# A change to a kernel

A Trainium2 kernel in raw Bass. Each change is traced through the code before it is run; then its result is given, and at the end why.

## The inputs

From the reference program:

~~~python
D_MODEL = 1024
BATCH = 1
SEQ = 256
DEPTH = 1
N_MEM = 256
HEAD_DIM = 64
N_GMLP_GROUPS = 6
N_FOX_HEADS = 6
N_MEM_HEADS = 4
D_GMLP = N_GMLP_GROUPS * HEAD_DIM
D_FOX = N_FOX_HEADS * HEAD_DIM
D_MEMQ = N_MEM_HEADS * HEAD_DIM
D_MIX = D_GMLP + D_FOX + D_MEMQ
D_IN = 2 * D_GMLP + 3 * D_FOX + N_FOX_HEADS + D_MEMQ
CHUNK = 128
Q_BLOCK = 128
D_FF = 4 * D_MODEL
RMS_EPS = 1e-6
NEG_INF = -1e30
DEPTH_2 = 2
N_MIXERS = 2
A_HEADS = 16
A_KV_HEADS = 2
A_HEAD_DIM = 64
WINDOW = 128
BLOCK = 128
NUM_BUCKETS = 32
MAX_DISTANCE = 128
B_HEADS = 16
Q_LORA = 256
KV_LORA = 128
QK_NOPE = 64
QK_ROPE = 32
V_DIM = 64
ROPE_BASE = 10000.0
D_FF_2 = 2816
EPS = 1e-6
NEG = -1e30
N_A_LAYERS = (DEPTH_2 + 1) // 2
N_B_LAYERS = DEPTH_2 // 2
A_IN_COLS = (A_HEADS + 2 * A_KV_HEADS) * A_HEAD_DIM
B_IN_COLS = Q_LORA + KV_LORA + QK_ROPE
_drawn_inputs = setup_inputs
def setup_inputs(seed=0):
    out = dict(first_inputs(seed))
    for name, value in second_inputs(seed + 1).items():
        if name != "x":
            out[name + "_2"] = value
    return out
def setup_inputs(seed=0):
    import zlib
    import numpy as np
    out = dict(_drawn_inputs(seed))
    spreads = {}
    factors = {'norm_mem': 8.0,
     'gmlp_v_norm': 3.056,
     'ffn_norm1_2': 3.314,
     'mix_norm_2': 3.024,
     'ffn_norm2_2': 3.421,
     'a_q_gain_2': 8.0,
     'a_k_gain_2': 8.0,
     'a_sinks_2': 4.31,
     'b_q_norm_2': 8.0,
     'b_kv_norm_2': 5.047,
     'b_q_gain_2': 8.0,
     'b_k_gain_2': 8.0}
    for name, (base, spread) in spreads.items():
        noise = np.random.default_rng([zlib.crc32(name.encode()), seed]).standard_normal(out[name].shape)
        drawn = base * np.exp(spread * noise) if base else spread * noise
        out[name] = __import__('jax').numpy.asarray(drawn.astype(out[name].dtype))
    for name, factor in factors.items():
        out[name] = (out[name] * factor).astype(out[name].dtype)
    return out
~~~

## The kernel

This version passes the check below. Parts that the changes do not touch are left out, as marked.

~~~python
import math
from contextlib import ExitStack
import concourse.bass as bass
from concourse import mybir
F32 = mybir.dt.float32
F32R = mybir.dt.float32r
I32 = mybir.dt.int32
ALU = mybir.AluOpType
ACT = mybir.ActivationFunctionType
AX = mybir.AxisListType
P = 128
TT = 2
TOK = TT * P
# ... lines 14 to 22 left out
def build(nc, i, out):
# ... lines 24 to 83 left out
    with ExitStack() as ctx:
# ... lines 85 to 105 left out
        ident = sb("ident", [P, P])
        tri = sb("tri", [P, 3 * P])
# ... lines 108 to 113 left out
        ps = ctx.enter_context(nc.psum_tensor("ps", [P, 8, 512], F32))
# ... lines 115 to 138 left out
        x_ready = sem("x_ready")
# ... lines 140 to 163 left out
        def load(b, source=None, turn=0):
            if b >= RAW:
                nc.sync.wait_ge(lo_ready, b - RAW + 1 + RAW * turn)
            source = blocks[b] if source is None else source
            nc.sync.dma_start(view(raw, b % RAW, shape(b)), source).then_inc(landed[b % RAW], 16)
# ... lines 169 to 177 left out
                nc.scalar.wait_ge(block_used, max(b - RING + 1, min(b - 1, 2)) + RAW * turn)
            nc.scalar.wait_ge(landed[b % RAW], 16 * (b // RAW + 1) + 16 * turn)
            n = size(b)
            nc.scalar.copy(w_hi[:, place(b), 0:n], raw[:, b % RAW, 0:n]).then_inc(hi_ready, 1)
        def split_block(b, turn=0):
            if b >= NB:
                return
            nc.vector.wait_ge(hi_ready, b + 1 + RAW * turn)
            n = size(b)
            nc.vector.tensor_tensor(w_lo[:, place(b), 0:n], raw[:, b % RAW, 0:n],
                                    w_hi[:, place(b), 0:n].bitcast(F32), ALU.subtract).then_inc(lo_ready, 1)
        QUARTERS = 4
        def split_quarter(b, quarter):
            if quarter == 0:
                nc.vector.wait_ge(hi_ready, b + 1)
            n = size(b) // QUARTERS
            cols = slice(quarter * n, (quarter + 1) * n)
            last = nc.vector.tensor_tensor(w_lo[:, place(b), cols], raw[:, b % RAW, cols],
# ... lines 196 to 201 stand in the diff
            return nc.tensor.matmul(to, still[1], moving[0], start=False, stop=stop, skip_group_check=True)
        def tokens(k):
            return h_hi[:, k, :], h_lo[:, k, :]
        def features_out(b, to, turn=0, wait_h=None, of=tokens):
            nc.tensor.wait_ge(lo_ready, b + 1 + RAW * turn)
            hi, lo = parts(b)
            k_n, cols = shape(b)
            for f in range(cols // P):
                for k in range(k_n):
                    if wait_h is not None and f == 0 and k % 2 == 0:
                        nc.tensor.wait_ge(h_lo_ready, wait_h + k // 2 + 1)
                    last = product(to(f), (hi[:, k, f * P:(f + 1) * P], lo[:, k, f * P:(f + 1) * P]),
                                   of(k), k == 0, k == k_n - 1)
            last.then_inc(block_used, 1)
        def wide_features_out(b, bank, turn=0, wait_h=None):
            nc.tensor.wait_ge(lo_ready, b + 1 + RAW * turn)
            hi, lo = parts(b)
            for f in range(2):
                for k in range(KD):
                    if wait_h is not None and f == 0 and k % 2 == 0:
                        nc.tensor.wait_ge(h_lo_ready, wait_h + k // 2 + 1)
                    nc.tensor.matmul(ps[:, bank + f, :], hi[:, k, f * P:(f + 1) * P], h_both[:, k, :, :].rearrange("p a b -> p (a b)"),
                                     start=k == 0, stop=False, skip_group_check=True)
                    last = nc.tensor.matmul(ps[:, bank + f, 0:TOK], lo[:, k, f * P:(f + 1) * P], h_both[:, k, 0, :],
                                            start=False, stop=k == KD - 1, skip_group_check=True)
            last.then_inc(block_used, 1)
        def sum_halves(to, bank):
            return nc.vector.tensor_reduce(to.rearrange("p (f t) -> p f t", f=2),
                                           ps[:, bank:bank + 2, :].rearrange("p f (h t) -> p f t h", h=2), AX.X, ALU.add)
        def tokens_out(b, to, turn=0, wait_h=None, h0=0, wait_k=None, half_done=None, before=None, half_count=1, of=tokens):
# ... lines 232 to 235 left out
            for t in order:
                if before and t == order[1]:
                    before()
                for c in range(0, cols, 512):
                    w = min(512, cols - c)
                    for k in range(k_n):
# ... lines 242 to 245 left out
                        last = product(to(t, c, w), [part[:, t * P:(t + 1) * P] for part in of(h0 + k)],
# ... lines 247 to 250 left out
        def tokens_half(b, half, bank, wait_h=None):
# ... lines 252 to 254 left out
            for t in range(TT):
                for k in range(k_n):
# ... lines 257 to 259 left out
                    last = product(ps[:, bank + t, 0:cols], [part[:, t * P:(t + 1) * P] for part in tokens(h)], (hi[:, k, :], lo[:, k, :]),
                                   h == 0, h == KD - 1)
            last.then_inc(block_used, 1)
        def y_bank(r, t):
            return (6, 0)[t] if STAGES[r][0] == "M" else 4 + 2 * t
        def turn_bank(n):
            return 2 if n in (2, 5, 8) else 0
# ... lines 267 to 272 left out
        def tile_squares(n, t, source):
            junk_free()
            squares["h"] += 1
            nc.scalar.activation(junk, source[:, t, :], ACT.Square,
                                 accum_out=sums[:, 2 * n + t:2 * n + t + 1]).then_inc(sumsq_ready, 1)
        def norm_scalar_sums(n, source, ready):
            for t in range(TT):
                ready(nc.scalar, t)
                tile_squares(n, t, source)
        def rsqrt_pool(to, sums_of, count, done, eps=EPS, negate=False):
            n = sums_of.shape[1]
            pool_then(nc.gpsimd.tensor_scalar(to, sums_of, 1.0 / count, eps, ALU.mult, ALU.add))
            last = nc.gpsimd.tensor_tensor(to, to, halves[:, 0:n], ALU.pow)
            if negate:
                pool_then(last)
                last = nc.gpsimd.tensor_scalar(to, to, -1.0, None, ALU.mult)
# ... lines 289 to 298 left out
                rsqrt_pool(rstd[:, c:c + 1], sums[:, c:c + 1], D, y_rstd)
        def norm_vector_diag(n):
            for t in range(TT):
                c = 2 * n + t
                nc.vector.wait_ge(norm_rstd, c + 1)
                if t == 0:
                    if n:
                        nc.vector.wait_ge(h_psum, 4 * n)
                    else:
                        nc.vector.wait_ge(tables_ready, 1)
                nc.vector.tensor_scalar(diag[:, t, :], ident[:, :], rstd[:, c:c + 1], None, ALU.mult).then_inc(diag_ready, 1)
        def norm_tensor_turn(n, source):
            for t in range(TT):
                nc.tensor.wait_ge(diag_ready, 2 * n + t + 1)
                for k in range(KD):
                    col = (k % 2) * TOK + t * P
                    last = nc.tensor.matmul(ps[:, k // 2, col:col + P], source[:, t, k * P:(k + 1) * P], diag[:, t, :],
                                            start=True, stop=True, skip_group_check=True)
                    if t == TT - 1 and k % 2:
# ... lines 318 to 332 stand in the diff
        row_diag_ready = sem("row_diag_ready")
        row_psum = sem("row_psum")
        row_ready = sem("row_ready")
        row = sb("row", [P, TOK])
        y_scale = sb("y_scale", [P, TT])
        row_of_both = row[:, :].unsqueeze(1).to_broadcast([P, 2, TOK])
        def row_vector_diag(n):
            for t in range(TT):
                nc.vector.wait_ge(norm_rstd, 2 * n + t + 1)
                nc.vector.tensor_scalar(y_scale[:, t:t + 1], token_scale(n, t), 0.5, None, ALU.mult)
                last = nc.vector.tensor_scalar(diag[:, t, :], ident[:, :], token_scale(n, t), None, ALU.mult)
            last.then_inc(row_diag_ready, 1)
        def row_tensor(n):
            nc.tensor.wait_ge(row_diag_ready, FEED[n] + 1)
            for t in range(TT):
                last = nc.tensor.matmul(ps[:, 4, t * P:(t + 1) * P], tri[:, 2 * P:3 * P], diag[:, t, :], start=True, stop=True, skip_group_check=True)
            last.then_inc(row_psum, 1)
        def row_vector_copy(n):
            nc.vector.wait_ge(row_psum, FEED[n] + 1)
            nc.vector.tensor_copy(row[:, :], ps[:, 4, 0:TOK]).then_inc(row_ready, 1)
            nc.vector.wait_ge(row_ready, FEED[n] + 1)
        def times_row(to, source):
            return nc.vector.tensor_tensor(to.rearrange("p (f t) -> p f t", f=2), source.rearrange("p (f t) -> p f t", f=2),
# ... lines 356 to 363 left out
        def norm_scalar_round(n):
            for j in range(4):
                nc.scalar.wait_ge(h_psum, 4 * n + j + 1)
                for half in range(2):
                    k = 2 * j + half
                    last = nc.scalar.activation(norm_home(n, k)[0], ps[:, turn_bank(n) + j, half * TOK:(half + 1) * TOK], ACT.Copy, scale=norm_gain(n, k))
                last.then_inc(h_hi_ready, 1)
        def norm_vector_split(n):
            for j in range(4):
                nc.vector.wait_ge(h_hi_ready, 4 * n + j + 1)
                for half in range(2):
                    k = 2 * j + half
                    home_hi, home_lo = norm_home(n, k)
                    last = nc.vector.scalar_tensor_tensor(home_lo, ps[:, turn_bank(n) + j, half * TOK:(half + 1) * TOK], norm_gain(n, k),
                                                          home_hi.bitcast(F32), ALU.mult, ALU.subtract)
                last.then_inc(h_lo_ready, 1)
        def y_block(r):
            return [first["out"] + 3, first["F0"] + 2 * I0 - 1,
                    first.get("F1", 0) + 3 * I1 - 1, first.get("a_out", 0) + 3, first.get("F2", 0) + 3 * I1 - 1,
                    first.get("F3", 0) + 3 * I1 - 1, first.get("b_out", 0) + 3, first.get("F4", 0) + 3 * I1 - 1][r]
# ... lines 384 to 388 left out
        def add_scaled(r, scale):
            for t in range(TT):
                for half in range(2):
# ... lines 392 to 396 left out
                    nc.vector.scalar_tensor_tensor(x[:, t, cols], ps[:, y_bank(r, t) + half, :], y_scale[:, t:t + 1] if scale is None else scale,
                                                   x[:, t, cols], ALU.mult, ALU.add).then_inc(x_ready, 1)
        def add_normed_scalar(r, m):
            for t in range(TT):
# ... lines 401 to 403 left out
                nc.scalar.activation(junk, ps[:, y_bank(r, t):y_bank(r, t) + 2, :].rearrange("p b c -> p (b c)"), ACT.Square,
                                     accum_out=sums[:, 32 + 2 * m + t:33 + 2 * m + t]).then_inc(y_sumsq, 1)
        def add_normed_vector(r, m):
            nc.vector.wait_ge(post_gain_landed, 16 * (m + 1))
            for t in range(TT):
                nc.vector.wait_ge(y_sumsq, 2 * m + t + 1)
                dve_then(nc.vector.tensor_tensor(xn[:, t, :], ps[:, y_bank(r, t):y_bank(r, t) + 2, :].rearrange("p b c -> p (b c)"),
# ... lines 411 to 413 left out
                for half in range(2):
                    cols = slice(512 * half, 512 * half + 512)
                    nc.vector.scalar_tensor_tensor(x[:, t, cols], xn[:, t, cols], rstd[:, c:c + 1], x[:, t, cols],
                                                   ALU.mult, ALU.add).then_inc(x_ready, 1)
# ... lines 418 to 438 left out
        o_psum = sem("o_psum")
        o_hi_ready = sem("o_hi_ready")
        o_lo_ready = sem("o_lo_ready")
        class Head:
# ... lines 443 to 450 left out
            def weights(self, t):
                at = t * P if self.causal else t * TOK
                return self.prob[:, at:at + self.keys(t)]
        def scores_tensor(pair):
            e = pair[0].e
            if e >= 2:
                nc.tensor.wait_ge(negmax_ready, e)
            for h in pair:
                if h.wait_tensor:
                    h.wait_tensor()
            for t in range(TT):
                n = pair[0].keys(t)
                for h in pair:
                    last = nc.tensor.matmul(ps[:, h.e % 2, t * TOK:t * TOK + n], h.q(t), h.k(n), start=True, stop=True, skip_group_check=True)
                    if t == TT - 1:
                        last.then_inc(scores_psum, 1)
        def turn_tensor(pair):
            e = pair[0].e
            if e >= 2:
                nc.tensor.wait_ge(turned_ready, e)
            for h in pair:
                nc.tensor.wait_ge(prob_ready, h.e + 1)
# ... lines 473 to 479 stand in the diff
            n = e // 2
            nc.tensor.wait_ge(turned_ready, e + 2)
            if n >= 2:
                nc.tensor.wait_ge(o_lo_ready, n - 1)
            for s in range(TT):
                q0 = s * P if pair[0].causal else 0
                for h in pair:
                    last = nc.tensor.matmul(ps[h.row:h.row + HD, 4 + n % 2, q0:TOK], h.v(s), prob_t[:, h.e % 2, s * TOK:(s + 1) * TOK - q0],
                                            start=s == 0, stop=s == TT - 1, skip_group_check=True)
                    if s == TT - 1:
# ... lines 490 to 498 stand in the diff
                    between(n)
                if 2 <= n < len(pairs) + 2:
                    turn_tensor(pairs[n - 2])
                if n >= 3:
                    values_tensor(pairs[n - 3])
                if after:
                    after(n)
        def out_rows(r, b, tile, t, begin, end):
            nc.tensor.wait_ge(lo_ready, b + 1)
            hi, lo = parts(b)
            still = h_hi[:, tile, t * P:(t + 1) * P], h_lo[:, tile, t * P:(t + 1) * P]
            for half in range(2):
                cols = slice(half * 512, (half + 1) * 512)
                last = product(ps[:, y_bank(r, t) + half, :], still, (hi[:, tile % 2, cols], lo[:, tile % 2, cols]), begin, end)
                if end and (t, half) in ((0, 1), (1, 0)):
                    last.then_inc(y_tile, 1)
            return last
        def exp_scalar(h):
            e = h.e
            nc.scalar.wait_ge(negmax_ready, e + 1)
            for t in range(TT):
                last = nc.scalar.activation(h.weights(t), h.weights(t), ACT.Exp, scale=-1.0, bias=nmx[:, e % 4, t:t + 1],
# ... lines 521 to 534 left out
        def attention_scalar(heads, between=None):
            pairs = pairs_of(heads)
            for n in range(len(pairs) + 3):
                if between:
                    between(n)
# ... lines 540 to 547 left out
        def max_vector(h):
# ... lines 549 to 554 left out
            for t in range(TT):
                n = h.keys(t)
                last = nc.vector.tensor_tensor_reduce(h.weights(t), ps[:, e % 2, t * TOK:t * TOK + n],
# ... lines 558 to 560 left out
        def prob_vector(pair):
# ... lines 562 to 567 left out
            for h in pair:
                for t in range(TT):
                    last = nc.vector.tensor_scalar(h.weights(t), h.weights(t), rden[:, h.e % 4, t:t + 1], None, ALU.mult)
# ... lines 571 to 576 left out
        def attention_vector(heads, between=None):
            pairs = pairs_of(heads)
            for n in range(len(pairs) + 4):
                if between:
                    between(n)
# ... lines 582 to 596 left out
        ws = carve(5388, G, P)
        oa = carve(5388, TT, 384)
# ... lines 599 to 634 left out
        PROJ = [(km, first["kv"], 4, True), (vm, first["kv"] + 1, 5, False), (uv[:, :, 384:768], I_V, 6, False),
# ... lines 636 to 649 left out
        heads_m1 = [head_mem(h) for h in range(HM)] + [head_fox(h) for h in range(H1)]
        NBK, AH = 32, 16
# ... lines 652 to 692 left out
        def bias_tensor(c):
# ... lines 694 to 696 left out
            for half in range(2):
                to, marks = ps[:, 2 * (c % 2) + half, :], hot[c % 2][:, half * 512:(half + 1) * 512]
                nc.tensor.matmul(to, table_hi, marks, start=True, stop=False, skip_group_check=True)
                last = nc.tensor.matmul(to, table_lo, marks, start=False, stop=True, skip_group_check=True)
# ... lines 701 to 744 left out
        E_A = len(heads_m1)
        A_TURN_BANK = [0, 1, 2, 6, 7]
# ... lines 747 to 759 left out
        heads_a = [head_a(h) for h in range(AH)]
        BH, QK = 16, 96
        qb = carve(0, TT, BH * QK)
        kvb = carve(3072, TT, BH * P)
        qk_t = arena[0:QK, 7168:8192].rearrange("p (b c) -> p b c", b=2)
# ... lines 765 to 767 left out
        cn = arena[:, 9932:10700].rearrange("p (t c) -> p t c", t=TT)
        kc = scratch[:, :].rearrange("p (t h d) -> p t h d", t=TT, h=BH)
# ... lines 770 to 778 left out
        qb_col, kb_col = keep[0:QK, 512:513], keep[0:QK, 513:514]
# ... lines 780 to 808 left out
        kc_ready = sem("kc_ready")
        qk_psum = sem("qk_psum")
        qk_out = sem("qk_out")
        E_B = E_A + AH
        def head_b(h):
            def wait_tensor():
                nc.tensor.wait_ge(qk_out, h + 1)
            return Head(E_B + h, lambda t: qk_t[:, h % 2, t * P:(t + 1) * P], lambda n: qk_t[:, h % 2, TOK:TOK + n],
                        lambda s: kvb[:, s, h * P + HD:(h + 1) * P], lambda t: causal[:, 2 * P - t * P:3 * P],
                        lambda t: minus_rs_q[:, q_at(t, h):q_at(t, h) + 1], h // 2, (h % 2) * HD, prob_causal,
                        wait_tensor=wait_tensor, wait_vector={0: lambda: nc.vector.wait_ge(qk_rstd, 3), EARLY: lambda: nc.vector.wait_ge(qk_rstd, 4)}.get(h))
        heads_b = [head_b(h) for h in range(BH)]
        def turn_qk_tensor(h):
            if h >= BH:
                return
            if h >= 2:
                nc.tensor.wait_ge(qk_out, h - 1)
            if h == EARLY_KEYS:
                nc.tensor.wait_ge(kc_ready, 2 * TT)
# ... lines 828 to 835 stand in the diff
                return
            nc.scalar.wait_ge(qk_psum, h + 1)
            if h >= 2:
                nc.scalar.wait_ge(scores_psum, E_B + h - 1)
            nc.scalar.activation(qk_t[:, h % 2, 0:TOK], ps[0:QK, 6 + h % 2, 0:TOK], ACT.Copy, scale=qb_col)
            nc.scalar.activation(qk_t[:, h % 2, TOK:2 * TOK], ps[0:QK, 6 + h % 2, TOK:2 * TOK], ACT.Copy, scale=kb_col).then_inc(qk_out, 1)
        def rope_queries(engine, then, tiles, h0, h1, buffers, done):
            for t in tiles:
                q = qb[:, t, :].rearrange("p (h d) -> p h d", h=BH)
                q1, q2 = q[:, h0:h1, HD:HD + 16], q[:, h0:h1, HD + 16:QK]
                a, b = buffers
                def turn(name):
                    return rot[name][:, t, :].unsqueeze(1).to_broadcast([P, h1 - h0, 16])
                engine.tensor_tensor(a, q1, turn("q1s"), ALU.mult)
                engine.tensor_tensor(b, q2, turn("q2s"), ALU.mult)
                engine.tensor_tensor(q1, q1, turn("q1c"), ALU.mult)
                then(engine.tensor_tensor(q2, q2, turn("q2c"), ALU.mult))
                engine.tensor_tensor(q1, q1, b, ALU.subtract)
# ... lines 854 to 866 left out
        def hidden_bank(bank):
            return lambda f: ps[:, bank, f * TOK:(f + 1) * TOK]
# ... lines 869 to 1011 left out
        def _(pool):
            pool_then(nc.gpsimd.memset(ident[:, :], 1.0))
            pool_then(nc.gpsimd.affine_select(out=ident[:, :], in_=ident[:, :], compare_op=ALU.is_equal, fill=0.0,
                                              base=0, pattern=[[-1, P]], channel_multiplier=1))
            pool_then(nc.gpsimd.memset(tri[:, 0:P], 0.0))
            pool_then(nc.gpsimd.memset(tri[:, P:3 * P], 1.0))
            pool_then(nc.gpsimd.affine_select(out=tri[:, P:2 * P], in_=tri[:, P:2 * P], compare_op=ALU.is_ge, fill=0.0,
# ... lines 1019 to 1033 left out
            nc.gpsimd.affine_select(out=ws, in_=ws, compare_op=ALU.is_ge, fill=0.0,
# ... lines 1035 to 1057 left out
            if "MA" in STAGES:
                pool.wait_ge(x_ready, 4)
# ... lines 1060 to 1082 left out
            if "MB" in STAGES:
# ... lines 1084 to 1087 left out
                pool.wait_ge(x_ready, 16)
# ... lines 1089 to 1095 left out
                for t in range(TT):
                    pool.wait_ge(k_sums, t + 1)
                    rsqrt_pool(rs_k[:, t * BH:(t + 1) * BH], ss_k[:, t * BH:(t + 1) * BH], QK, qk_rstd)
# ... lines 1099 to 1106 left out
                rsqrt_pool(minus_rs_q[:, early], ss_q[:, early], 1, qk_rstd, eps=QK * EPS, negate=True)
                pool.wait_ge(q_sums, 2)
                late = slice(TT * EARLY, TT * BH)
                rsqrt_pool(minus_rs_q[:, late], ss_q[:, late], 1, qk_rstd, eps=QK * EPS, negate=True)
# ... lines 1111 to 1116 left out
        def _(sp):
# ... lines 1118 to 1120 left out
            for source in gain_sources:
                n = source.shape[0] * KD
                sp.dma_start(gain_rows[row:row + n, :], source.rearrange("a (k p) -> (a k) p", p=P)).then_inc(gain_landed, 16)
# ... lines 1124 to 1141 left out
            sp.dma_start(gq, i["b_q_gain_2"][0:1, :].to_broadcast([P, QK])).then_inc(pos_landed, 16)
            sp.dma_start(gk, i["b_k_gain_2"][0:1, :].to_broadcast([P, QK])).then_inc(pos_landed, 16)
            load(3)
            sp.dma_start(ws, i["gmlp_w_s"][0].rearrange("g t s -> t g s")).then_inc(small_landed, 16)
# ... lines 1146 to 1152 left out
            if "F0" in STAGES:
                relu_steps(sp, relu_load)
                load(b_down(I0 - 1))
                sp.wait_ge(x_ready, 4)
# ... lines 1157 to 1174 left out
            for t in range(TT):
                sp.wait_ge(x_ready, x_halves(len(STAGES) - 1, t, 1))
# ... lines 1177 to 1179 left out
        def _(scalar):
# ... lines 1181 to 1188 left out
            def project_out(p):
                to, b, bank, _ = PROJ[p]
                halves_of = p in PROJ_HALVES
                scalar.wait_ge(block_used, b + (2 if halves_of else 1))
                n = to.shape[2]
                source = ps[:, bank:bank + 2, 0:n] if halves_of else ps[:, bank, :].rearrange("p (a b) -> p a b", a=2)[:, :, 0:n]
                nc.scalar.copy(to, source).then_inc(proj_out, 1)
# ... lines 1196 to 1249 left out
            attention_scalar(heads_m1, gated_round)
# ... lines 1251 to 1253 left out
            def norm_scalar(n, r, late):
                scalar.wait_ge(x_ready, x_halves(r, 0, 1))
                tile_squares(n, 0, x)
                norm_scalar_round(n)
                scalar.wait_ge(x_ready, x_halves(r, 1, 1))
# ... lines 1259 to 1272 left out
            if "MA" in STAGES:
                norm_scalar(4, 2, late_block("F1"))
                def turned_a(p):
# ... lines 1276 to 1279 left out
                    to = qt_a[:, 2 * p - 2:2 * p, :] if p else kt_a[:, :, :]
                    nc.scalar.activation(to, ps[:, A_TURN_BANK[p], :].rearrange("p (k t) -> p k t", k=2), ACT.Copy,
# ... lines 1282 to 1289 left out
                for p in range(5):
                    b = first["a_in"] + p
                    scalar.wait_ge(block_used, b + 1)
                    to = qa[:, :, 256 * p - 256:256 * p] if p else kva
                    if p == 0:
                        scalar.wait_ge(norm_rstd, 10)
                    for t in range(TT):
                        last = nc.scalar.activation(to[:, t, :], ps[:, 4 + p % 4, 256 * t:256 * t + 256], ACT.Copy, scale=token_scale(4, t))
# ... lines 1298 to 1314 left out
                attention_scalar(heads_a, late_turned)
# ... lines 1316 to 1320 left out
            if "MB" in STAGES:
# ... lines 1322 to 1324 left out
                for p, (kinds, c0, w) in enumerate(((((2, 256, 384), (4, 384, 416)), 256, 160), (((0, 0, 256),), 0, 256))):
                    b = first["b_in"] + p
                    scalar.wait_ge(block_used, b + 1)
                    bank = ps[:, 4 + p, :].rearrange("p (t c) -> p t c", t=TT)
                    if p == 0:
                        scalar.wait_ge(norm_rstd, 16)
                    for t in range(TT):
                        last = nc.scalar.activation(cb[:, t, c0:c0 + w], bank[:, t, 0:w], ACT.Copy, scale=token_scale(7, t))
                    last.then_inc(c_out, 1)
                    for at, begin, end in kinds:
                        for t in range(TT):
# ... lines 1336 to 1338 left out
                            nc.scalar.activation(junk[:, begin:end], bank[:, t, begin - c0:end - c0], ACT.Square, scale=token_scale(7, t),
# ... lines 1340 to 1348 left out
                bank = ps[:, 0:4, :].rearrange("p b c -> p (b c)")
                nc.scalar.copy(kvb[:, 0, :], bank).then_inc(up_scalar, 1)
                nc.scalar.activation(kc[:, 0, :, 0:HD], heads_of(bank), ACT.Square).then_inc(k_squares, 1)
# ... lines 1352 to 1355 left out
                nc.scalar.activation(kc[:, 1, :, 0:HD], heads_of(kvb[:, 1, :]), ACT.Square).then_inc(k_squares, 1)
                for t in range(TT):
# ... lines 1358 to 1361 left out
                    bank = ps[:, 2 + 2 * t:4 + 2 * t, :].rearrange("p b c -> p (b c)")
                    nc.scalar.copy(qb[:, t, 0:1024], bank).then_inc(up_scalar, 1)
                    nc.scalar.activation(q_sq[t][:, 0:1024], bank, ACT.Square).then_inc(q_squares, 1)
                scalar.wait_ge(block_used, up + 3)
                nc.scalar.copy(qb[:, :, 1024:1536], ps[:, 0:2, :]).then_inc(up_scalar, 1)
# ... lines 1367 to 1375 left out
                def next_pair(n):
# ... lines 1377 to 1380 left out
                attention_scalar(heads_b, next_pair)
# ... lines 1382 to 1386 left out
        def _(vector):
# ... lines 1388 to 1410 left out
            def gelu_begin(n):
                vector.wait_ge(proj_out, 3 + n)
                source = gelu_of(n)
                dve_then(nc.vector.tensor_tensor(g1[n], source, source, ALU.mult))
                dve_then(nc.vector.tensor_scalar(g1[n], g1[n], 0.044715, 1.0, ALU.mult, ALU.add))
                nc.vector.tensor_tensor(g1[n], g1[n], source, ALU.mult).then_inc(gelu_in, 1)
            def gelu_end(n):
                vector.wait_ge(gelu_tanh, n + 1)
                source = gelu_of(n)
                dve_then(nc.vector.scalar_tensor_tensor(source, g1[n], 1.0, source, ALU.add, ALU.mult))
                dve_then(nc.vector.tensor_scalar(source, source, 0.5, None, ALU.mult))
# ... lines 1422 to 1482 left out
            def gated_split(n):
                if n == 1:
                    vector.wait_ge(mixed_psum, 1)
                    for t in range(TT):
                        for g in range(G):
                            c = slice(g * HD, (g + 1) * HD)
                            last = nc.vector.scalar_tensor_tensor(oa[:, t, c], ps[:, 6 + t, c], bs_t[:, g:g + 1], uv[:, t, c], ALU.add, ALU.mult)
                    last.then_inc(oa_ready, 1)
                if n == 3:
                    for a, (h, bank) in enumerate(((slice(0, 2), ps[:, 6, :]), (slice(2, 3), ps[:, 7, 0:256]))):
                        vector.wait_ge(oa_hi, a + 1)
                        nc.vector.tensor_tensor(h_lo[:, h, :], bank.rearrange("p (k t) -> p k t", t=TOK), h_hi[:, h, :].bitcast(F32),
# ... lines 1495 to 1499 left out
            attention_vector(heads_m1, gated_split)
# ... lines 1501 to 1522 left out
            if "MA" in STAGES:
# ... lines 1524 to 1560 left out
                attention_vector(heads_a, between_a)
# ... lines 1562 to 1566 left out
            if "MB" in STAGES:
                norm_vector(7, late_block("F3"))
                vector.wait_ge(b_small, 64)
                def latent(n, at, cols):
                    vector.wait_ge(c_rstd, n)
                    vector.wait_ge(c_out, n)
                    for t in range(TT):
                        last = nc.vector.scalar_tensor_tensor(cn[:, t, cols], cb[:, t, cols], rs_c[:, at + t:at + t + 1],
                                                              c_gain[:, cols], ALU.mult, ALU.mult)
                    last.then_inc(cn_ready, 1)
                def split_latent(n, h, bank):
                    vector.wait_ge(c_hi, n)
                    nc.vector.tensor_tensor(h_lo[:, h, :], bank.rearrange("p (k t) -> p k t", t=TOK), h_hi[:, h, :].bitcast(F32),
# ... lines 1580 to 1594 left out
                def key_sums(t):
                    vector.wait_ge(k_squares, t + 1)
                    of = ss_k[:, t * BH:(t + 1) * BH]
                    dve_then(nc.vector.tensor_reduce(of, kc[:, t, :, 0:HD], AX.X, ALU.add))
                    nc.vector.tensor_scalar(of, of, ss_c[:, 4 + t:5 + t], None, ALU.add).then_inc(k_sums, 1)
                def whole_keys(t, h0, h1):
# ... lines 1601 to 1606 left out
                    nc.vector.tensor_tensor(kc[:, t, h0:h1, 0:HD], kvb[:, t, :].rearrange("p (h c) -> p h c", h=BH)[:, h0:h1, 0:HD],
                                            rs.to_broadcast([P, h1 - h0, HD]), ALU.mult)
                    nc.vector.tensor_tensor(kc[:, t, h0:h1, HD:QK], cb[:, t, 384:416].unsqueeze(1).to_broadcast([P, h1 - h0, 32]),
                                            rs.to_broadcast([P, h1 - h0, 32]), ALU.mult).then_inc(kc_ready, 1)
                def query_sums(t, h0, h1):
                    return nc.vector.tensor_reduce(ss_q[:, q_at(t, h0):q_at(t, h0) + h1 - h0],
                                                   q_sq[t][:, h0 * QK:h1 * QK].rearrange("p (h d) -> p h d", d=QK), AX.X, ALU.add)
# ... lines 1614 to 1627 left out
                query_sums(1, 0, EARLY).then_inc(q_sums, 1)
                vector.wait_ge(q_squares, 4)
                for t in range(TT):
                    last = query_sums(t, EARLY, BH)
                last.then_inc(q_sums, 1)
                def between_vector(n):
                    if n < TT:
                        whole_keys(n, EARLY_KEYS, BH)
                    if 2 <= n < 8:
                        for q in (2 * n - 4, 2 * n - 3):
                            split_quarter(up + 3 + q // QUARTERS, q % QUARTERS)
                    if n == 10:
                        split_block(first["b_out"] + 3)
                attention_vector(heads_b, between_vector)
                split_block(first["b_out"] + 4)
                add_scaled(6, 1.0)
            if "F4" in STAGES:
                ffn_vector("F4", 8, 7, first["b_out"] + 6)
# ... lines 1646 to 1654 stand in the diff
                    tensor.wait_ge(proj_out, PROJ_FREE[p])
                if p in PROJ_HALVES:
                    for half in halves_now:
                        tokens_half(b + half, half, bank, wait_h=4 if p == 2 and half == 0 else None)
                elif features:
                    features_out(b, lambda f: ps[:, bank, f * TOK:(f + 1) * TOK], wait_h=0 if p == 0 else None, of=memory_tokens if p == 0 else tokens)
                else:
                    tokens_out(b, lambda t, c, w: ps[:, bank, t * TOK + c:t * TOK + c + w], of=memory_tokens)
            project(0)
            tensor.wait_ge(h_hi_ready, 4)
            tensor.wait_ge(h_lo_ready, 4)
            norm_tensor_turn(1, x)
            project(1)
            project(2)
            tensor.wait_ge(table_ready, 1)
            bias_tensor(0)
            project(3)
            bias_tensor(1)
            project(4, (0,))
            bias_tensor(2)
            project(4, (1,))
            bias_tensor(3)
            project(5)
            bias_tensor(4)
            project(6)
            bias_tensor(5)
            project(7)
            bias_tensor(6)
            tensor.wait_ge(lf_ready, 1)
            nc.tensor.matmul(ps[0:6, 7, 0:TOK], lf[:, 0, :], tri[:, P:3 * P], start=True, stop=False, skip_group_check=True)
            nc.tensor.matmul(ps[0:6, 7, 0:TOK], lf[:, 1, :], tri[:, 0:2 * P], start=False, stop=True, skip_group_check=True).then_inc(ct_psum, 1)
            project(8)
# ... lines 1687 to 1693 stand in the diff
            tensor.wait_ge(proj_out, 9)
            def gated_turn(n):
                if n == 0:
                    tensor.wait_ge(v_ready, 1)
                    tensor.wait_ge(ws_t_ready, 3)
                    tensor.wait_ge(nct_ready, 1)
                    for t in range(TT):
                        for g in range(G):
                            last = nc.tensor.matmul(ps[:, 6 + t, g * HD:(g + 1) * HD], ws_t[:, g, :], uv[:, t, 384 + g * HD:384 + (g + 1) * HD],
                                                    start=True, stop=True, skip_group_check=True)
                    last.then_inc(mixed_psum, 1)
                    tensor.wait_ge(bias_out, CHUNKS)
                if n == 2:
# ... lines 1707 to 1714 stand in the diff
                return out_rows(0, first["out"] + place // 2, tile, t, place == 0, place == KD - 1)
            def early_rows_m1(n):
                if n == 4:
                    tensor.wait_ge(oa_lo, 2)
                    out_m1(0, 0)
                    out_m1(1, 0)
                if n == 5:
                    tensor.wait_ge(negmax_ready, E_A)
                    out_m1(0, 1)
                    out_m1(1, 1).then_inc(block_used, 1)
                if n == 6:
# ... lines 1726 to 1732 stand in the diff
                out_m1(2, t)
            tensor.wait_ge(o_lo_ready, 3)
            for t in range(TT):
                last = out_m1(3, t)
            last.then_inc(block_used, 1)
            tensor.wait_ge(o_lo_ready, 4)
            for t in range(TT):
                out_m1(4, t)
            tensor.wait_ge(o_lo_ready, 5)
            for t in range(TT):
                last = out_m1(5, t)
            last.then_inc(block_used, 1)
            def out_pair(stage, pair, t):
                r, pairs_ahead = {"a_out": (3, 5), "b_out": (6, 13)}[stage]
                nc.tensor.wait_ge(o_lo_ready, pairs_ahead + pair + 1)
                last = out_rows(r, first[stage] + pair // 2, pair, t, pair == 0, pair == KD - 1)
                if pair % 2 and t == TT - 1:
                    last.then_inc(block_used, 1)
# ... lines 1751 to 1753 left out
                        out_pair(stage, pair, t)
            if "F0" in STAGES:
                plain_tensor_turn(2)
                relu_steps(tensor, relu_tensor)
                second_product("F0", b_down(I0 - 1), I0 - 1, (I0 - 1) % 3, False, True)
            def ffn_tensor(st, n):
                plain_tensor_turn(n)
                swiglu_steps(tensor, st, lambda st, s, turn=0: swiglu_tensor(st, n, s, turn))
                second_product(st, b_lower(st, I1 - 1), I1 - 1, (I1 - 1) % 2, False, True)
            if "F1" in STAGES:
                ffn_tensor("F1", 3)
            if "MA" in STAGES:
                plain_tensor_turn(4)
                def turn_a(p):
                    tensor.wait_ge(a_scaled, p + 1)
                    if p >= 3:
                        tensor.wait_ge(a_squares, p)
                    for k in range(2):
# ... lines 1772 to 1778 stand in the diff
                        tensor.wait_ge(a_squares, p - 3)
                    tokens_out(first["a_in"] + p, lambda t, c, w: ps[:, 4 + p % 4, t * TOK + c:t * TOK + c + w],
                               wait_h=16 if p == 0 else None, before=(lambda: scores_tensor(heads_a[0:2])) if p == 4 else None)
                    if p >= 2:
                        turn_a(p - 2)
                def late_turns(n):
                    if n == 1:
                        turn_a(3)
                        tensor.wait_ge(a_turned_out, 3)
                    if n == 4:
                        turn_a(4)
                def early_rows_a(n):
                    if n == 5:
                        tensor.wait_ge(a_turned_out, 5)
                        out_pair("a_out", 0, 0)
                    if n == 6:
                        out_pair("a_out", 1, 0)
                    if n == 7:
                        out_pair("a_out", 2, 0)
                    if n == 8:
                        tensor.wait_ge(negmax_ready, E_B)
                        out_pair("a_out", 0, 1)
                        out_pair("a_out", 1, 1)
                    if n == 9:
                        out_pair("a_out", 2, 1)
                        out_pair("a_out", 3, 0)
# ... lines 1805 to 1811 stand in the diff
                ffn_tensor("F3", 6)
            if "MB" in STAGES:
                plain_tensor_turn(7)
                for p in range(2):
                    tokens_out(first["b_in"] + p, lambda t, c, w: ps[:, 4 + p, t * TOK + c:t * TOK + c + w],
                               wait_h=28 if p == 0 else None)
                def turn_latent(n, chunks, bank):
                    tensor.wait_ge(cn_ready, n)
# ... lines 1820 to 1827 stand in the diff
                tokens_out(up, lambda t, c, w: ps[:, 4 * t + c // 512, 0:w], h0=2, half_done=up_half,
                           before=lambda: tensor.wait_ge(c_squares, 6))
                tensor.wait_ge(k_squares, 1)
                turn_latent(2, [0, 1], 0)
# ... lines 1832 to 1837 stand in the diff
                tensor.wait_ge(q_roped, 1)
                turn_qk_tensor(0)
                turn_qk_tensor(1)
                def next_pair(n):
                    turn_qk_tensor(2 * n + 2)
                    turn_qk_tensor(2 * n + 3)
                def early_rows_b(n):
                    if n == 7:
                        out_pair("b_out", 0, 0)
                        out_pair("b_out", 1, 0)
                    if n == 8:
                        tensor.wait_ge(negmax_ready, E_B + BH)
                        out_pair("b_out", 0, 1)
                        out_pair("b_out", 1, 1)
                    if n == 9:
                        out_pair("b_out", 2, 0)
                        out_pair("b_out", 2, 1)
                        out_pair("b_out", 3, 0)
# ... lines 1856 to 1862 stand in the diff
def kernel(**inputs):
    import numpy as np
    import concourse.bacc as bacc
    from concourse.bass_utils import run_bass_kernel_spmd
    nc = bacc.Bacc("TRN2", target_bir_lowering=False, num_devices=1)
    arrays, args = {}, {}
    for name, value in inputs.items():
        a = np.ascontiguousarray(value)
        arrays[f"in_{name}"] = a
        args[name] = nc.dram_tensor(f"in_{name}", a.shape, mybir.dt.from_np(a.dtype), kind="ExternalInput").ap()
    first_of = [-3.0e38] + [float(k if k <= 16 else math.ceil(16 * 8 ** ((k - 16) / 16))) for k in range(1, 32)]
    pairs = np.array([[a, b] for a, b in zip(first_of, first_of[1:] + [3.0e38])], np.float32)
    constants = {"bucket_edges": np.concatenate([pairs] * 4),
                 "rope_freq": (np.float32(10000.0) ** (-np.arange(0, 32, 2, dtype=np.float32) / np.float32(32)))[None, :]}
    for name, a in constants.items():
        arrays[f"const_{name}"] = a
        args[name] = nc.dram_tensor(f"const_{name}", a.shape, F32, kind="ExternalInput").ap()
    out = nc.dram_tensor("out", (TOK, D), F32, kind="ExternalOutput").ap()
# ... lines 1881 to 1883 left out
~~~

## The check

Each version is built for the chip and then run in the instruction-level simulator with its race detector on. The run must end, and the outputs must be finite and agree with the reference within bounds. A version can fail by a data race, a semaphore race, a deadlock, NaN or inf, wrong values, a read of memory that it has not written, or a refusal by the build. The simulator fills memory that was never written with NaN and refuses most reads of bytes that still belong to an earlier tile. The race detector takes semaphore waits and drains, with what follows from them, as order. Queue order serves between TensorE's matmuls and transposes, except in the row-tile case below; on another engine it does not order a compute instruction's write after an earlier compute instruction's read, whatever the distance. It also counts as data races, when nothing orders them, two engines on one PSUM bank and 32-partition quadrant, reads included; two matmuls from different row tiles of one tiling mode into one bank and quadrant; and two Pool instructions in which different Q7 cores both read or both write the same 16 partitions, the cores being counted from each operand's start partition. A wait on an engine's compute instruction covers its earlier compute instructions. Most reads of SBUF or PSUM bytes last written under another tensor's name are refused, padding included.

## Change 1, to the kernel above

~~~diff
--- before.py
+++ after.py
@@ -196,6 +196,11 @@
                                            w_hi[:, place(b), cols].bitcast(F32), ALU.subtract)
             if quarter == QUARTERS - 1:
                 last.then_inc(lo_ready, 1)
+        def turned(to, source):
+            return nc.tensor.matmul(to, source, ident[:, :], start=True, stop=True, skip_group_check=True)
+        def keep_busy(bank, count):
+            for _ in range(count):
+                nc.tensor.matmul(ps[:, bank, 0:TOK], ident[:, :], tri[:, 0:TOK], start=True, stop=True, skip_group_check=True)
         def product(to, still, moving, start, stop):
             nc.tensor.matmul(to, still[0], moving[0], start=start, stop=False, skip_group_check=True)
             nc.tensor.matmul(to, still[0], moving[1], start=False, stop=False, skip_group_check=True)
@@ -318,15 +323,23 @@
                         last.then_inc(h_psum, 1)
         def x_halves(r, t, half):
             return 4 * r + 2 * t + half + 1
+        TURN_IDLE = {2: (5, 2, 2), 3: (2, 3, 2)}
         def plain_tensor_turn(n):
-            for t in range(TT):
+            ahead, amid, behind = TURN_IDLE.get(n, (0, 0, 3))
+            left = y_bank(n - 2, 0) + 1
+            keep_busy(turn_bank(n) + 3, ahead)
+            for t in range(TT):
+                if t:
+                    nc.tensor.wait_ge(x_ready, x_halves(n - 2, 0, 1))
+                    keep_busy(left, amid)
                 for half in range(2):
                     nc.tensor.wait_ge(x_ready, x_halves(n - 2, t, half))
                     for k in range(4 * half, 4 * half + 4):
                         col = (k % 2) * TOK + t * P
-                        last = nc.tensor.transpose(ps[:, turn_bank(n) + k // 2, col:col + P], x[:, t, k * P:(k + 1) * P], ident[:, :])
+                        last = turned(ps[:, turn_bank(n) + k // 2, col:col + P], x[:, t, k * P:(k + 1) * P])
                         if t == TT - 1 and k % 2:
                             last.then_inc(h_psum, 1)
+            keep_busy(left, behind)
         def token_scale(n, t):
             return rstd[:, 2 * n + t:2 * n + t + 1]
         FEED = {2: 0, 3: 1, 5: 2, 6: 3, 8: 4}
@@ -473,7 +486,7 @@
                 for s in range(TT):
                     for t in range(s if h.causal else 0, TT):
                         col = s * TOK + t * P - (s * P if h.causal else 0)
-                        last = nc.tensor.transpose(ps[:, 2 + h.e % 2, col:col + P], h.weights(t)[:, s * P:(s + 1) * P], ident[:, :])
+                        last = turned(ps[:, 2 + h.e % 2, col:col + P], h.weights(t)[:, s * P:(s + 1) * P])
                 last.then_inc(turned_psum, 1)
         def values_tensor(pair):
             e = pair[0].e
@@ -490,9 +503,10 @@
                         last.then_inc(o_psum, 1)
         def pairs_of(heads):
             return [heads[n:n + 2] for n in range(0, len(heads), 2)]
-        def attention_tensor(heads, between=None, after=None, begun=0):
+        def attention_tensor(heads, between=None, after=None, begun=0, idle={}):
             pairs = pairs_of(heads)
             for n in range(len(pairs) + 3):
+                keep_busy(5, idle.get(n, 0))
                 if begun <= n < len(pairs):
                     scores_tensor(pairs[n])
                 if between:
@@ -828,8 +842,8 @@
             if h == EARLY:
                 nc.tensor.wait_ge(q_roped_late, 1)
             for t in range(TT):
-                nc.tensor.transpose(ps[0:QK, 6 + h % 2, t * P:(t + 1) * P], qb[:, t, h * QK:(h + 1) * QK], ident[:, :])
-                last = nc.tensor.transpose(ps[0:QK, 6 + h % 2, TOK + t * P:TOK + (t + 1) * P], kc[:, t, h, :], ident[:, :])
+                turned(ps[0:QK, 6 + h % 2, t * P:(t + 1) * P], qb[:, t, h * QK:(h + 1) * QK])
+                last = turned(ps[0:QK, 6 + h % 2, TOK + t * P:TOK + (t + 1) * P], kc[:, t, h, :])
             last.then_inc(qk_psum, 1)
         def turned_qk_scalar(h):
             if h >= BH:
@@ -1646,9 +1660,11 @@
         @block.tensor
         def _(tensor):
             tensor.wait_ge(tables_ready, 1)
+            keep_busy(6, 4)
             tensor.wait_ge(gain_landed, 16 * len(gain_sources))
             nc.tensor.transpose(ps[:, 7, 0:GAIN_ROWS], gain_rows[:, :], ident[0:GAIN_ROWS, 0:GAIN_ROWS]).then_inc(gain_psum, 1)
             norm_tensor_turn(0, mem)
+            keep_busy(6, 5)
             def project(p, halves_now=(0, 1)):
                 _, b, bank, features = PROJ[p]
                 if p in PROJ_FREE and halves_now[0] == 0:
@@ -1687,7 +1703,7 @@
             tensor.wait_ge(ws_ready, 1)
             tensor.wait_ge(proj_out, 8)
             for g in range(G):
-                nc.tensor.transpose(ps[:, 5 + g // 4, g % 4 * P:(g % 4 + 1) * P], ws[:, g, :], ident[:, :])
+                turned(ps[:, 5 + g // 4, g % 4 * P:(g % 4 + 1) * P], ws[:, g, :])
             nc.tensor.transpose(ps[:, 6, 256:262], bs, ident[0:6, 0:6]).then_inc(ws_psum, 1)
             bias_tensor(7)
             tensor.wait_ge(bias_out, CHUNKS - 1)
@@ -1707,8 +1723,8 @@
                     tensor.wait_ge(oa_ready, 1)
                     for k in range(3):
                         for t in range(TT):
-                            last = nc.tensor.transpose(ps[:, 6 + k // 2, k % 2 * TOK + t * P:k % 2 * TOK + (t + 1) * P],
-                                                       oa[:, t, k * P:(k + 1) * P], ident[:, :])
+                            last = turned(ps[:, 6 + k // 2, k % 2 * TOK + t * P:k % 2 * TOK + (t + 1) * P],
+                                                       oa[:, t, k * P:(k + 1) * P])
                     last.then_inc(oa_psum, 1)
             def out_m1(tile, t):
                 place = M1_TILES.index(tile)
@@ -1726,7 +1742,7 @@
                     tensor.wait_ge(o_lo_ready, 2)
                     out_m1(6, 0)
                     out_m1(7, 0)
-            attention_tensor(heads_m1, gated_turn, early_rows_m1)
+            attention_tensor(heads_m1, gated_turn, early_rows_m1, idle={2: 4, 3: 2, 4: 2})
             out_m1(6, 1)
             out_m1(7, 1).then_inc(block_used, 1)
             for t in range(TT):
@@ -1772,7 +1788,7 @@
                         for t in range(TT):
                             c = k * P
                             source = qa[:, t, 256 * (p - 1) + c:256 * (p - 1) + c + P] if p else kd[:, t, c:c + P]
-                            last = nc.tensor.transpose(ps[:, A_TURN_BANK[p], k * TOK + t * P:k * TOK + (t + 1) * P], source, ident[:, :])
+                            last = turned(ps[:, A_TURN_BANK[p], k * TOK + t * P:k * TOK + (t + 1) * P], source)
                     last.then_inc(a_turned, 1)
                 for p in range(5):
                     if p >= 4:
@@ -1805,7 +1821,7 @@
                         out_pair("a_out", 3, 1)
                         out_pair("a_out", 4, 0)
                         out_pair("a_out", 4, 1)
-                attention_tensor(heads_a, late_turns, early_rows_a, begun=1)
+                attention_tensor(heads_a, late_turns, early_rows_a, begun=1, idle={2: 1, 3: 3, 4: 1})
                 late_rows("a_out")
             if "F2" in STAGES:
                 ffn_tensor("F2", 5)
@@ -1820,8 +1836,9 @@
                     for k in chunks:
                         for t in range(TT):
                             col = (k - chunks[0]) * TOK + t * P
-                            last = nc.tensor.transpose(ps[:, bank, col:col + P], cn[:, t, k * P:(k + 1) * P], ident[:, :])
+                            last = turned(ps[:, bank, col:col + P], cn[:, t, k * P:(k + 1) * P])
                     last.then_inc(c_turned, 1)
+                    keep_busy(*((6, 6), (1, 3))[n - 1])
                     tensor.wait_ge(c_lo, n)
                 up = first["b_up"]
                 turn_latent(1, [2], 7)
@@ -1832,6 +1849,7 @@
                 tokens_out(up + 1, lambda t, c, w: ps[:, 2 + 2 * t + c // 512, 0:w], half_done=up_half,
                            before=lambda: tensor.wait_ge(up_vector, 1))
                 tokens_out(up + 2, lambda t, c, w: ps[:, t, 0:w])
+                keep_busy(7, 6)
                 tensor.wait_ge(q_squares, 4)
                 tensor.wait_ge(kc_ready, 2)
                 tensor.wait_ge(q_roped_first, 1)
@@ -1856,7 +1874,7 @@
                         out_pair("b_out", 3, 1)
                         out_pair("b_out", 4, 0)
                         out_pair("b_out", 4, 1)
-                attention_tensor(heads_b, next_pair, early_rows_b)
+                attention_tensor(heads_b, next_pair, early_rows_b, idle={0: 6, 1: 2, 2: 3, 3: 3})
                 late_rows("b_out")
             if "F4" in STAGES:
                 ffn_tensor("F4", 8)
~~~

### Trace

1. The hunks, in order.
 - Helpers: `turned` is a matmul against `ident` with start and stop set. `keep_busy(bank, count)` issues dummy matmuls writing `ps[:, bank, 0:TOK]` from `ident` and `tri[:, 0:TOK]`.
 - `plain_tensor_turn`: transposes become `turned`; dummies go to `turn_bank(n)+3` before, to `left = y_bank(n-2,0)+1` amid and behind.
 - `turn_tensor`, `turn_qk_tensor`, ws, oa, `turn_a`, `turn_latent`: transpose becomes `turned`.
 - `attention_tensor`: `keep_busy(5, idle[n])` at the head of a trip.
 - Tensor block start: dummies on bank 6 before and after `norm_tensor_turn(0, mem)`.
 - `turn_latent`: dummies on bank 6, then bank 1, after the `c_turned` increment.
 - Before `q_squares` 4: six dummies on bank 7.

2. Operands of `turned`. `matmul(to, source, ident)` gives source.T @ ident, the transpose, with source stationary. For `qb[:, t, h*QK:(h+1)*QK]` the output has 96 rows, matching `ps[0:QK, ...]`. For ws, oa, cn and the weights it is 128 by 128. The dtype is F32 as far as printed; `norm_tensor_turn` already multiplies x slices by `diag` the same way. An fp32 matmul by identity could round only if the operands were float32r; `ident = sb("ident", [P, P])` shows no dtype, and the weights use `.bitcast(F32)` where they are rounded, so plain tiles look F32. The old transpose required in and out alike. Finite values give zero products elsewhere; masked scores after exp are finite. Closed.

3. Startup dummies. `tensor.wait_ge(tables_ready, 1)` precedes `keep_busy(6, 4)`. They read `ident` and `tri[:, 0:256]`: columns 0:128 memset 0, 128:384 memset 1, then a select on P:2P. Are those done before `tables_ready`? The increment is in the left-out lines. The passing code already used `ident` right after that wait, and `norm_vector_diag` waits the same. `row_tensor` and lf use tri later. Pool issues ident first, then tri; the increment could lie between only if the name meant ident alone; "tables" covers both. Bank 6 is otherwise first used by `project(2)` with `start`. Nobody reads bank 6 before. Closed, subject to the left-out increment.

4. The second startup dummies, `keep_busy(6, 5)` after `norm_tensor_turn(0, mem)`. That turn writes banks 0 to 3; gains sit in bank 7. Bank 6 is in PROJ `(uv[:, :, 384:768], I_V, 6)`, not yet issued. Closed.

5. `plain_tensor_turn` head. TURN_IDLE has n = 2 and 3 only; others give (0,0,3). For n=2 `turn_bank` is 2, so bank 5 gets 5 dummies before any x_ready wait. Who uses bank 5? y of stage 0 (r=0, "M1") is at `(6, 0)[t]`, with halves in banks 6, 7, 0, 1. Bank 5 carried values output: `4 + n % 2` for odd pairs. Last pairs: heads_m1 has HM+H1 = 10 heads, 5 pairs, n = 0..4. Bank 5 holds pairs 1 and 3. Their readers make `o_hi_ready`/`o_lo_ready`; the tensor queue waits `o_lo_ready` 5 before its last out rows, and pair 3's split came at 4. Covered.

6. n=3: r = 1 ("F0"), `turn_bank` 0, so bank 3 gets 2 dummies. F0's y banks are 4+2t: 4,5,6,7. `second_product` for the final step has consumed the hidden values, and needs the vector/scalar reads of hidden banks finished before it. The last two steps' hidden outputs are read by relu and split before the last second product waits on the split. The waits inside are left out, but the passing turn itself writes bank 3 (k=6,7) only after x_ready. Here the dummies come after `second_product(... I0-1 ...)`, whose operand derives from the hidden reads. If scalar rounds and vector subtracts from PSUM, the lo wait covers both. Closed on that footing.

7. `left`. n=2: y_bank(0,0)+1 = 7, holding y of t=0, half 1. Amid dummies come after `wait_ge(x_ready, x_halves(0,0,1))` = 2, which counts the add of bank 7. But bank 7 could have another reader: `add_normed_scalar` squares both banks, only for normed stages. n=3: 4+1 = 5, after x_halves(1,0,1) = 6. If the add is `add_normed_vector`, x_ready follows the tensor_tensor that read the bank, and y_sumsq covers scalar. Dummies behind come after x_halves(r,1,1). Does another tensor write or a reader touch `left` next? The matmuls are in queue order. Closed for `left`, for n=2 to 8: r=2 (n=4): r is F1, bank 5; n=5: r=3 "MA": its STAGES[r][0] is "M", so y_bank = (6,0), left = 7. n=8: left 7.

8. Does the diag path or `row_tensor` use bank 4 only? `ps[:, 4, ...]`, after the turn. Not bank 5 or 7.

9. `keep_busy(5, idle)` in attention. Trip n of the tensor: scores n, turns n-2, values n-3. Bank 5 is written by values of odd pairs: at trip 4 (pair 1), 6 (pair 3). m1: idle at 2, 3, 4, all before values of pair 1 at trip 4. So bank 5 then holds what preceded, last the ws turn into `ps[:, 5 + g // 4]`, i.e. banks 5 and 6. Are ws_t copies from bank 5 finished by trip 2? `gated_turn(0)` waits `ws_t_ready` 3 at trip 0. And bias_tensor(7) uses banks 2 and 3. Closed. Is another mark waited? `proj_out` 9 is waited before. Closed.

10. heads_a: idle {2:1, 3:3, 4:1}, with 8 pairs, values at trip 4 is after `keep_busy`. Bank 5's prior use: a_in p=1 at `4 + p % 4` = 5. Scalar copies it to qa; `a_squares`, if on the PSUM bank, might read too. p=1 copying is before `a_scaled`; `turn_a(p)` waits `a_scaled` p+1, `turn_a(1)` waits 2 (p=3 trip). Whether squares read the bank or qa is left out. The wait `if p >= 4: ... a_squares, p - 3` gives 1 at p=4, which reuses bank 4 for p=4: squares of p=1 read with... `turn_a(3)` waits a_squares 3 and runs at trip 1, `late_turns(1)`, before trip 2. That covers p=1 squares. Closed.

11. heads_b: idle {0:6, 1:2, 2:3, 3:3}. Bank 5 before: `up+1` writes `2 + 2t + c//512`: banks 2,3 (t=0) and 4,5 (t=1). Scalar reads bank 4:6 by copy to qb then Square into q_sq, incrementing q_squares. The queue waits `q_squares` 4 before `turn_qk_tensor(0)`. For t=1 both reads precede later squares. Latent bank 5 (p=1) was earlier. Closed.

12. `turn_latent(1, [2], 7)` then `keep_busy(6, 6)`. Bank 6 last held F3's y for t=1; `plain_tensor_turn(7)` waited x_halves(5,1,·), so those reads ended, and `b_in` uses banks 4 and 5. Closed. `turn_latent(2, [0, 1], 0)` fills bank 0, columns 0:512; the dummies use bank 1. Bank 1 held the t=0 keys, copied and squared by scalar from `ps[:, 0:4, :]`, and `tensor.wait_ge(k_squares, 1)` covers both reads. Later split_latent reads bank 0, not 1. Closed.

13. `keep_busy(7, 6)` after `up + 2`. Bank 7 held t=1 of `up` (banks 4 to 7, `4 * t + c // 512`). Scalar's square for t=1 reads `kvb[:, 1, :]`, so the copy from PSUM is the vector's, counted by `up_vector`. The queue waited `up_vector` 1 before t=1 of `up + 1`. Does 1 cover bank 7, or only banks 4 and 5? The copy's lines are left out; scalar's twin takes all four banks in one instruction. The mandatory later waits `q_squares` 4 and `kc_ready` 2 come after the dummies, so only `up_vector` 1 guards them. It suffices if the vector copies all four banks at once.

14. Semaphore counts: no dummy increments anything, and every old `last.then_inc` stays on the final matmul, because `last` takes the value returned by `turned`. `h_psum`, `turned_psum`, `qk_psum`, `c_turned` and `a_turned` keep their totals. The extra wait repeats one already met in order for half 1. No cycle arises: the dummies wait on nothing further.

15. Open accumulation: each dummy's `start` clears the bits of its bank. Is any group open there? The y groups at trips 2 to 4 live in banks 6, 7, 0, 1, not 5, and values pair 1 opens after trip 4's dummies. In the turns all y groups are stopped. Closed; the row position is one full 128-row tile, so no row-tile conflict.

16. Weighing: no certain fault is found. The riskiest new access is the bank 7 dummy before `q_squares`, closed by `before=lambda: tensor.wait_ge(up_vector, 1)` on a whole-bank reading of the hidden copy. Next is bank 3 ahead of turn 3. The forecast is a pass, with a data race on a PSUM bank as the leading alternative.

Verdict before the run: it passes the check (chance of passing: 77 in 100).

### Result

The version failed with a data race.

~~~text
PsumBankConflict: PSUM bank conflict (core 0): Activation READ(ps) and the earlier PE WRITE(ps) both use PSUM bank 5, partitions 0-31, and nothing orders them: the earlier instruction is PE instruction #3195 and engine Activation is only synchronized with PE instructions through #3194.
Prior Instruction I-6834 :  PE Matmult out=[dt.float32@ps_set+2560:[[4096, 128], [1, 256]]] in=[dt.float32@tri_set:[[384, 128], [1, 256]], dt.float32@ident_set:[[128, 128], [1, 128]]] start_tensor_calc=True stop_tensor_calc=True tile_size=(128, 128) tile_position=(0, 0) 
Current Instruction I-1585 : ACT TensorCopy wait:S[o_psum]>=12 out=[dt.float32r@h_both_set:[[4096, 128], [1, 256]]] in=[dt.float32@ps_set+2560:[[4096, 128], [1, 256]]]  update:S[o_hi_ready]++1
~~~

## Trying a fix

Activation's copy from bank 5 waits for `o_psum` 12, which covers PE through #3194; PE #3195, a 256-column product of `ident` and `tri`, is a dummy. `e` runs on across stages: `heads_m1` holds ten heads, so the first pair of `heads_a` has `e` 10 and `n` 5, and raises `o_psum` to 12. `values_tensor` puts it in bank `4 + n % 2` = 5 at trip 3. The next trip opens with `keep_busy(5, 1)` from `4: 1`, over unread sums. Steps 9 and 10 took trip-local parity. The dummy must precede trip 3's values, so trip 3 on bank 5 is a place. The same slip is absent elsewhere: `heads_m1` first fills bank 5 at trip 4, `heads_b` (`n` 13) at trip 3, each after its dummies.

~~~diff
--- before.py
+++ after.py
@@ -1822,5 +1822,5 @@
                         out_pair("a_out", 4, 0)
                         out_pair("a_out", 4, 1)
-                attention_tensor(heads_a, late_turns, early_rows_a, begun=1, idle={2: 1, 3: 3, 4: 1})
+                attention_tensor(heads_a, late_turns, early_rows_a, begun=1, idle={2: 1, 3: 4})
                 late_rows("a_out")
             if "F2" in STAGES:
~~~

All dummies of `heads_a` now come before its first values in bank 5, whose earlier readers are covered by `turn_a(3)` through `a_scaled` 4 and `a_squares` 3. No count or wait changes, and the number of dummies stays. What remains is a fault later in the run that this one hid, chiefly `keep_busy(7, 6)`, which likely rests on `up_vector` 1 covering the whole copy of banks 4 to 7. A pass is expected. Chance of passing: 82 in 100.

The patched version passed the check.

The pass confirms that moving the dummy to trip 3 cures the fault in the simulator; the patched version was not run on a chip. It adds no order and gives up only the filler at trip 4. "The dummy must precede trip 3's values" is too strong: it could also follow a wait for that pair's readers. That `a_scaled` and `a_squares` cover earlier readers rests on left-out lines, as does the `up_vector` worry; the pass showed no later fault, at `keep_busy(7, 6)` or elsewhere.

## Why change 1 failed

A dummy product is a real write: its bank has to be free of results that are still to be read. Before the change, bank 5's next writer was the values product two pairs on, at trip 5, behind `wait_ge(o_lo_ready, n - 1)`. On a chip, the Trainium skill's PSUM page says, overlapping accesses of two engines to one bank and quadrant raise `PSUM_COLLISION` and corrupt reads; a dummy that lands before the read overwrites the values.

The trace in hindsight. Step 10 went wrong in taking "values at trip 4 is after `keep_busy`" to speak of the first values in bank 5. It carried over step 9's "Bank 5 is written by values of odd pairs", where local and global numbers agree, and then checked only bank 5's earlier users.

The offset was in print: `E_A = len(heads_m1)`, and `e = pair[0].e` in `values_tensor`. Step 15 asked whether a group was open; a finished product that awaits its reader needs the same care.

Step 11 left out this count for `heads_b` too. There the dummies are safe because the last of them, at trip 3, precede the first values product, and the patched version gives `heads_a` the same order.

To carry over. When dummy matmuls are added to a fixed PSUM bank inside a shared routine, recompute for every caller which bank each real result takes, from the index that really selects it, and check that the readers of each earlier result in the dummy's bank are ordered before the dummy.
